# A change to a kernel

A Trainium2 kernel in raw Bass. Each change is traced through the code before it is run; then its result is given, and at the end why.

## The inputs

From the reference program:

~~~python
D_MODEL = 1024
BATCH = 1
SEQ = 1024
DEPTH = 1
CHUNK = 64
PLE_DIM = 256
EPS = 1e-6
LRU_WIDTH = D_MODEL // 2
LRU_BLOCKS = 8
LRU_BLOCK = LRU_WIDTH // LRU_BLOCKS
CONV_WIDTH = 4
LRU_C = 8.0
N_Q_HEADS = 8
N_KV_HEADS = 2
HEAD_DIM = 64
Q_GROUP = N_Q_HEADS // N_KV_HEADS
WINDOW = 128
WINDOW_CHUNKS = WINDOW // CHUNK
ATTN_WIDTH = N_Q_HEADS * HEAD_DIM
KV_WIDTH = N_KV_HEADS * HEAD_DIM
MIX_WIDTH = LRU_WIDTH + ATTN_WIDTH
IN_WIDTH = 2 * LRU_WIDTH + ATTN_WIDTH + 2 * KV_WIDTH
D_FF = 4 * D_MODEL
NEG_INF = -1e30
kernel_name = "hymba_rglru_swa_sink_alibi_block"
_drawn_inputs = setup_inputs
def setup_inputs(seed: int = 0) -> dict:
    key = jax.random.key(seed)
    ks = jax.random.split(key, 24)
    f32 = jnp.float32
    def nrm(k, shape, scale):
        return jax.random.normal(k, shape, f32) * scale
    def gain(k, shape):
        return 1.0 + 0.05 * jax.random.normal(k, shape, f32)
    a0 = jax.random.uniform(ks[10], (DEPTH, LRU_WIDTH), f32, 0.9, 0.999)
    base = a0 ** (1.0 / LRU_C)
    lam = jnp.log(base) - jnp.log1p(-base)
    return {
        "x": nrm(ks[0], (BATCH, SEQ, D_MODEL), 1.0),
        "p": nrm(ks[1], (DEPTH, BATCH, SEQ, PLE_DIM), 1.0),
        "g_mix": gain(ks[2], (DEPTH, D_MODEL)),
        "w_in": nrm(ks[3], (DEPTH, D_MODEL, IN_WIDTH), D_MODEL ** -0.5),
        "w_conv": nrm(ks[4], (DEPTH, CONV_WIDTH, LRU_WIDTH), CONV_WIDTH ** -0.5),
        "b_conv": nrm(ks[5], (DEPTH, LRU_WIDTH), 0.02),
        "w_lru_a": nrm(ks[6], (DEPTH, LRU_BLOCKS, LRU_BLOCK, LRU_BLOCK), LRU_BLOCK ** -0.5),
        "b_lru_a": nrm(ks[7], (DEPTH, LRU_WIDTH), 0.02),
        "w_lru_i": nrm(ks[8], (DEPTH, LRU_BLOCKS, LRU_BLOCK, LRU_BLOCK), LRU_BLOCK ** -0.5),
        "b_lru_i": nrm(ks[9], (DEPTH, LRU_WIDTH), 0.02),
        "lru_lambda": lam,
        "sinks": nrm(ks[11], (DEPTH, N_Q_HEADS), 0.5),
        "g_lru_out": gain(ks[12], (DEPTH, LRU_WIDTH)),
        "g_attn_out": gain(ks[13], (DEPTH, ATTN_WIDTH)),
        "w_out": nrm(ks[14], (DEPTH, MIX_WIDTH, D_MODEL), MIX_WIDTH ** -0.5),
        "g_ffn": gain(ks[15], (DEPTH, D_MODEL)),
        "w_ff1": nrm(ks[16], (DEPTH, D_MODEL, D_FF), D_MODEL ** -0.5),
        "w_ff2": nrm(ks[17], (DEPTH, D_FF, D_MODEL), D_FF ** -0.5),
        "g_ple": gain(ks[18], (DEPTH, D_MODEL)),
        "w_ple_gate": nrm(ks[19], (DEPTH, D_MODEL, D_MODEL), D_MODEL ** -0.5),
        "w_ple_proj": nrm(ks[20], (DEPTH, PLE_DIM, D_MODEL), PLE_DIM ** -0.5),
        "g_final": gain(ks[21], (D_MODEL,)),
    }
def setup_inputs(seed=0):
    import zlib
    import numpy as np
    out = dict(_drawn_inputs(seed))
    spreads = {}
    factors = {'b_lru_a': 21.369, 'b_lru_i': 8.0, 'g_ple': 25.929}
    for name, (base, spread) in spreads.items():
        noise = np.random.default_rng([zlib.crc32(name.encode()), seed]).standard_normal(out[name].shape)
        drawn = base * np.exp(spread * noise) if base else spread * noise
        out[name] = __import__('jax').numpy.asarray(drawn.astype(out[name].dtype))
    for name, factor in factors.items():
        out[name] = (out[name] * factor).astype(out[name].dtype)
    return out
~~~

## The kernel

This version passes the check below. Parts that the changes do not touch are left out, as marked.

~~~python
from contextlib import ExitStack
import numpy as np
import concourse.bass as bass
from concourse import mybir
F32 = mybir.dt.float32
F32R = mybir.dt.float32r
ALU = mybir.AluOpType
ACT = mybir.ActivationFunctionType
AX = mybir.AxisListType
P = 128
SEQ = 1024
D = 1024
# ... lines 13 to 15 left out
LT = LRU // P
ATT = D // 2
HD = 64
NQ, NKV = 8, 2
CHUNK = 64
KVW = NKV * HD
# ... lines 22 to 50 left out
FIRST_FF = ((1, 2, 0, 3), (4, 5, 1, 2))
GATE_AT = [7, 10, 13, 16]
# ... lines 53 to 83 left out
SUM_BANKS = (0, 1, 3, 2)
# ... lines 85 to 93 left out
for _name, _n in (("g_mix", KD), ("w_conv", 4 * LT), ("b_conv", LT), ("b_lru_a", LT), ("b_lru_i", LT),
                  ("lru_lambda", LT), ("g_lru_out", LT), ("g_attn_out", LT), ("g_ffn", KD), ("g_ple", KD),
                  ("g_final", KD), ("sinks", 8)):
    VEC[_name] = slice(sum(v.stop - v.start for v in VEC.values()), sum(v.stop - v.start for v in VEC.values()) + _n)
NVEC = sum(v.stop - v.start for v in VEC.values())
def build(nc, x, p, vectors, gates_w, w_in, w_out, w_ff1, w_ff2, w_ple_gate, w_ple_proj, alibi, out):
    ctx = ExitStack()
    with ctx:
        KB = 1024
        base = -(-(nc.sbuf_base) // 32) * 32
        def at(name, offset, shape, dt=F32):
            return nc.alloc_sbuf_tensor_at(name, shape, dt, offset=base + offset)
        def sem(name):
            return ctx.enter_context(nc.semaphore(name))
        XT, HH, HL, WH, WL, ST = 0, 32 * KB, 64 * KB, 96 * KB, 112 * KB, 128 * KB
        T, Y, G, Q = 144 * KB, 160 * KB, 176 * KB, 192 * KB
        KV = 208 * KB
        xT = at("xT", XT, [P, KD, SEQ])
        h_hi = at("h_hi", HH, [P, KD, SEQ], F32R)
        h_lo = at("h_lo", HL, [P, KD, SEQ], F32R)
        w_hi = at("w_hi", WH, [P, 2, PIECE], F32R)
# ... lines 115 to 120 stand in the diff
        lru_i = at("lru_i", T + 4 * KB, [P, SEQ])
        lru_u = at("lru_u", T + 8 * KB, [P, SEQ])
        lane = at("lane", T + 12 * KB, [P, LT + 1, SEQ])
        gl = at("gl", G, [P, LT, SEQ])
        r_lru = at("r_lru", G + 12 * KB, [P, SEQ])
        qT = at("qT", Q, [P, SEQ // CHUNK, LT, CHUNK])
        kT = at("kT", KV, [P, PAD + SEQ])
        vT = at("vT", KV + 4 * (PAD + SEQ), [P, PAD + SEQ])
        v_first = at("v_first", T + 8 * KB, [P, SEQ // CHUNK // 2, P])
        v_second = at("v_second", Y + 12 * KB, [P, SEQ // CHUNK // 2, P])
        prob = at("prob", G, [P, 2, 1024])
        probT = at("probT", G + 8 * KB, [P, 1024])
        bias = at("bias", G + 12 * KB, [P, 512])
        r_ffn = at("r_ffn", ST + 3 * 4 * HP, [P, SEQ])
        raw = ((at("raw00", G, [P, LT, HALF]), at("raw01", T, [P, LT, HALF])),
               (at("raw10", T + 8 * KB, [P, LT, HALF]), at("raw11", Q, [P, LT, HALF])))
        usq = at("usq", KV + 4 * (PAD + SEQ), [P, 2, HALF])
        u22 = at("u22", Y + 12 * KB, [P, 2, HALF])
        w1_raw = (at("w1_raw0", WL + 8 * KB, [P, PIECE]), at("w1_raw1", WL, [P, PIECE]))
        slot_at = (WH + 8 * KB, WH + 12 * KB, ST, ST + 4 * KB, ST + 8 * KB, Y, Y + 4 * KB)
        slot_hi = [at(f"slot_hi{i}", o, [P, LT, P], F32R)[:, :, :] for i, o in enumerate(slot_at)]
        slot_lo = [at(f"slot_lo{i}", o + 2 * KB, [P, LT, P], F32R)[:, :, :] for i, o in enumerate(slot_at)]
        s2_raw = at("s2_raw", slot_at[1] + 2 * KB, [P, LT, P])[:, :, :]
        s4_raw = at("s4_raw", Y + 8 * KB, [P, LT, P])[:, :, :]
        s1_raw = at("s1_raw", Y + 10 * KB, [P, LT, P])[:, :, :]
        w2_set = at("w2_set", WH, [P, 2, D])
        late_set = [at(f"late_set{i}", HL + 8 * KB * i, [P, 2, D]) for i in range(len(LATE_SETS))]
        ring_at = (WL + 8 * KB, WL, WH + 8 * KB, WH, T, T + 8 * KB, G, G + 8 * KB, Y, Y + 8 * KB, Q, Q + 8 * KB)
        left_hi = [at(f"left_hi{i}", o, [P, HALF], F32R) for i, o in enumerate(ring_at)]
        left_lo = [at(f"left_lo{i}", o + 2 * KB, [P, HALF], F32R) for i, o in enumerate(ring_at)]
        left_raw = [at(f"left_raw{i}", o + 2 * KB, [P, HALF]) for i, o in enumerate(ring_at)]
        right_hi = [at(f"right_hi{i}", o + 4 * KB, [P, HALF], F32R) for i, o in enumerate(ring_at)]
        right_lo = [at(f"right_lo{i}", o + 6 * KB, [P, HALF], F32R) for i, o in enumerate(ring_at)]
        right_raw = [at(f"right_raw{i}", o + 6 * KB, [P, HALF]) for i, o in enumerate(ring_at)]
# ... lines 155 to 162 left out
        t_hi = {1: at("t1_hi", G + 8 * KB, [P, LT, HALF], F32R), 2: at("t2_hi", T, [P, LT, HALF], F32R),
                3: h_hi[:, 0:LT, 0:HALF], 4: at("t4_hi", Q + 8 * KB, [P, LT, HALF], F32R)}
        t_lo = {1: at("t1_lo", G, [P, LT, HALF], F32R), 2: at("t2_lo", T + 8 * KB, [P, LT, HALF], F32R),
                3: h_lo[:, 0:LT, 0:HALF], 4: at("t4_lo", Q, [P, LT, HALF], F32R)}
# ... lines 167 to 169 left out
        pT = at("pT", T + 8 * KB, [P, 2, SEQ])
        pT_hi = at("pT_hi", T, [P, 2, SEQ], F32R)
        pT_lo = at("pT_lo", T + 8 * KB, [P, 2, SEQ], F32R)
        pw_hi = at("pw_hi", G + 8 * KB, [P, PIECE], F32R)
# ... lines 174 to 176 left out
        gt = at("gt", Q, [P, 2, HALF])
        r_fin = at("r_fin", KV, [P, SEQ])
        sq2 = at("sq2", Q + 4 * KB, [P, RING, HALF])
        acc2 = at("acc2", KV + 4 * (PAD + SEQ), [P, SEQ])
        total_lo = at("total_lo", T + 4 * KB, [P, SEQ], F32R)
        lru_total_hi = at("lru_total_hi", Y + 12 * KB, [P, SEQ], F32R)
        att_total_hi = at("att_total_hi", T + 12 * KB, [P, SEQ], F32R)
# ... lines 184 to 190 left out
                            ("esink", [P, 2, 8]), ("den", [P, 2, 8])):
            small[name] = at(name, at_byte, shape)
            if name == "r_mix":
                mix_total_hi = at("mix_total_hi", at_byte, shape, F32R)
            at_byte += -(-4 * int(np.prod(shape[1:])) // 32) * 32
        r_mix, ident, ones, vec = (small[n] for n in ("r_mix", "ident", "ones", "vec"))
        relu = at("relu", KV + 2 * 4 * (PAD + SEQ), [P, 2, HALF])
        ones_r = at("ones_r", at_byte, [P, P], F32R)
        nsink, eps, lam = (small[n] for n in ("nsink", "eps", "lam"))
        nmax, smax, esink, den = (small[n] for n in ("nmax", "smax", "esink", "den"))
        (v_mix, v_conv, v_bconv, v_ba, v_bi, v_lam, v_lru, v_att, v_ffn, v_ple, v_fin, sink) = (
            vec[:, VEC[n]] for n in VEC)
        c_tanh, c_exp = lam[:, 4, :], lam[:, 5, :]
        bank = [ctx.enter_context(nc.psum_tensor(f"bank{i}", [P, HALF], F32)) for i in range(8)]
        x_in = [sem(f"x_in{i}") for i in range(8)]
        stage_in = [sem(f"stage_in{i}") for i in range(STAGES)]
        vec_in, gatew_in, bias_in, p_in = sem("vec_in"), sem("gatew_in"), sem("bias_in"), sem("p_in")
        pw_in, pw_high, pw_ready, pp_kept = sem("pw_in"), sem("pw_high"), sem("pw_ready"), sem("pp_kept")
        last_square = sem("last_square")
        first_w_in, first_x_in, third_x_in, last_done = (
            sem(n) for n in ("first_w_in", "first_x_in", "third_x_in", "last_done"))
# ... lines 212 to 217 stand in the diff
        main_done, gates_done, ss_done, vt_done, s_done, pt_done, o_done, ff1_done, gate_done, ple_done = (
            sem(n) for n in ("main_done", "gates_done", "ss_done", "vt_done", "s_done", "pt_done", "o_done",
                             "ff1_done", "gate_done", "ple_done"))
        w_high, h_high, sq_done, rms_done, lam_exp, gates_sig, lru_tanh, lru_exp, lru_root = (
            sem(n) for n in ("w_high", "h_high", "sq_done", "rms_done", "lam_exp", "gates_sig", "lru_tanh",
                             "lru_exp", "lru_root"))
        gelu_done, vt_read, exp_done, pt0_read, pp_high, gate_sig, x_scaled = (
            sem(n) for n in ("gelu_done", "vt_read", "exp_done", "pt0_read", "pp_high", "gate_sig", "x_scaled"))
        dve_chain, lam_abs, lam_ready, h_ready, main_free, conv_done, lru_m2, state_done = (
            sem(n) for n in ("dve_chain", "lam_abs", "lam_ready", "h_ready", "main_free", "conv_done", "lru_m2",
                             "state_done"))
        y_done, y_normed, s_read, max_done, den_done, pt1_read, o_read, pads_ready = (
            sem(n) for n in ("y_done", "y_normed", "s_read", "max_done", "den_done", "pt1_read", "o_read",
                             "pads_ready"))
        att_normed, ffn_scaled, ffn_high, ffn_ready = (
            sem(n) for n in ("att_normed", "ffn_scaled", "ffn_high", "ffn_ready"))
        w1_in = (sem("w1_in0"), sem("w1_in1"))
        w1_high, w1_split, s_made, prod_done = (sem(n) for n in ("w1_high", "w1_split", "s_made", "prod_done"))
        w2_in, w2_made, w2_spilled = (sem(n) for n in ("w2_in", "w2_made", "w2_spilled"))
        late_in, late_made = sem("late_in"), sem("late_made")
        p1_read, p5_read, u2_made, c22_made, c12_made, c21_made = (
            sem(n) for n in ("p1_read", "p5_read", "u2_made", "c22_made", "c12_made", "c21_made"))
        u_scaled, u_squared, u_summed = sem("u_scaled"), sem("u_squared"), sem("u_summed")
        spilled_b22, spilled_t12, spilled_b21, spilled_b11 = (
            sem(n) for n in ("spilled_b22", "spilled_t12", "spilled_b21", "spilled_b11"))
        r_banked, t_banked, step_done = sem("r_banked"), sem("t_banked"), sem("step_done")
        ring_in = [sem(f"ring_in{i}") for i in range(8)]
        left_high, left_ready, right_high, right_ready = (
            sem(n) for n in ("left_high", "left_ready", "right_high", "right_ready"))
        t_made, t_high, t_ready = ({i: sem(f"{n}{i}") for i in (1, 2, 3, 4)} for n in ("t_made", "t_high", "t_ready"))
        fin_diagonal, fin_spread, fin_kept = (sem(n) for n in ("fin_diagonal", "fin_spread", "fin_kept"))
        y_added, pp_ready, gate_scaled, x_gated, fin_ready = (
            sem(n) for n in ("y_added", "pp_ready", "gate_scaled", "x_gated", "fin_ready"))
        def half(hf):
            return slice(hf * HALF, (hf + 1) * HALF)
# ... lines 253 to 282 left out
        def total_rest(eng, n):
            src, hi, lo = total_parts(n)
            eng.wait_ge(total_high, SPLIT_SUMS.index(n) + 1)
            eng.tensor_tensor(lo, src, hi, ALU.subtract).then_inc(total_low, 1)
# ... lines 287 to 294 left out
        def yl(j):
            return lane[:, j, :]
# ... lines 297 to 300 left out
        def by_chunk(ap):
            return ap.rearrange("p (c q) -> p c q", q=CHUNK)
        def slot(n):
            return n % 2
        def main_bank(g):
            if g < L0:
                if g < 8:
                    return bank[g], None
                return bank[g % IN_BANKS], g - 8 if g < 12 else g - IN_BANKS
            if g < A0:
                i = (g - L0) % OUT_BANKS
                if g - L0 < OUT_BANKS:
                    return bank[i], max(q for q in range(L0) if q % IN_BANKS == i)
                return bank[i], g - OUT_BANKS
            i = A_BANKS[(g - A0) % 4]
            if g - A0 < 4:
                return bank[i], max(q for q in range(L0, A0) if (q - L0) % OUT_BANKS == i) if i < OUT_BANKS else None
            return bank[i], g - 4
        def in_group(g):
            if g < 8:
                return (g % 4) // 2, g // 4, g % 2
            return g // 4, (g % 4) // 2, g % 2
        def gate_block(i, n):
            m = n ^ i
            return slice(m * HD, (m + 1) * HD)
        def place(s):
            return (s % 2, s // 2) if s < 4 else (s // 2, s % 2)
        def piece_free(eng, n):
            if n < 2:
                eng.wait_ge(main_done, 6 + 2 * n)
            elif n < IN_PIECES:
                eng.wait_ge(main_done, 4 * (n + 1))
            elif n < IN_PIECES + 2:
                eng.wait_ge(main_done, L0 + 8 * (n - IN_PIECES + 1))
            else:
                eng.wait_ge(main_done, A0 + 12 + 4 * (n - IN_PIECES - 2))
        def tokens(part):
            return slice(PARTS[part][0], sum(PARTS[part]))
        def span(n):
            return (half(n % 2), HALF) if n < SS_FIN else (tokens(n - SS_FIN), PARTS[n - SS_FIN][1])
        def ring_tile(ring, q):
            return ring[:, q % RING, :] if q < SQ_BY[SS_FIN] else ring[:, q % RING, 0:PARTS[LAST][1]]
        def result(k, part):
            return xT[:, k, tokens(part)]
        def cell(q):
            m, t = CELLS[q]
            first, width = GATE_TOKENS[t]
            return m, t, slice(first, first + width), width
        def scaled(k):
            return xT[:, k, tokens(LAST)]
# ... lines 351 to 374 left out
        block = ctx.enter_context(nc.Block())
        @block.sync
        def _(sp):
# ... lines 378 to 400 left out
            for n in range(2, IN_PIECES):
                load_piece(n, w_in, n)
                if n == 2:
                    sp.dma_start(gate_w[:, :, :, :], gates_w).then_inc(gatew_in, 16)
            load_piece(IN_PIECES, w_out, 0)
            sp.wait_ge(y_normed, LT)
            sp.dma_start(bias[:, :], alibi).then_inc(bias_in, 16)
# ... lines 408 to 472 left out
            def sp_block(b, u_before, w1_next, w2_out, w2_next, u_at):
                spill_b21((b[0] - 1, b[1], b[2]), u_before)
                if w1_next is not None:
                    sp.wait_ge(w1_split, at_block(b, PRODUCTS, -PRODUCTS))
                    load_w1(w1_next, b[0] % 2)
                if w2_out is not None:
                    spill_w2(b, w2_out)
                spill_b22(b, u_b22[u_at])
                if w2_out is not None:
# ... lines 482 to 550 left out
            for part in range(LAST):
                for pair in range(KD // 2):
                    k = 2 * pair
                    sp.wait_ge(out_ready[k], part + 1)
                    sp.wait_ge(out_ready[k + 1], part + 1)
                    sp.dma_start(out_tiles[:, k:k + 2, tokens(part)], result(slice(k, k + 2), part)
# ... lines 557 to 563 left out
            sp.wait_ge(last_done, 16 * (len(SP_STORES) + len(ACT_STORES)))
        @block.gpsimd
        def _(pool):
            pool.memset(ident[:, :], 0.0).then_inc(pool_chain, 1)
            pool.memset(ones[:, :], 1.0).then_inc(consts, 1)
            pool.memset(eps[:, :], EPS).then_inc(consts, 1)
            pool.wait_ge(pool_chain, 1)
            pool.affine_select(out=ident[:, :], in_=ident[:, :], compare_op=ALU.not_equal, fill=1.0,
                               base=0, pattern=[[-1, P]], channel_multiplier=1).then_inc(consts, 1)
            def low(s):
                n, h = place(s)
                pool.wait_ge(w_high, s + 1)
                o = h * HP
                lo, hi = w_lo[:, slot(n), o:o + HP], w_hi[:, slot(n), o:o + HP]
                pool.tensor_tensor(lo, stage[:, s % STAGES, :], hi, ALU.subtract).then_inc(w_split, 1)
            def sums(n, ring, total):
                for i in range(SQ_TILES[n]):
                    add_square(pool, n, i, ring, total)
            def probs(u):
                pool.wait_ge(den_done, u + 1)
                e = prob[:, u % 2, :].rearrange("p (b k) -> p b k", k=P)
                pool.tensor_tensor(e, e, den[:, u % 2, :].unsqueeze(2).to_broadcast([P, 8, P]),
# ... lines 586 to 591 stand in the diff
                total_rest(pool, n)
            pool.wait_ge(w_split, 2 * 7)
            low(2 * 7)
            low(2 * 7 + 1)
            for u in range(UNITS):
                if u == 3:
                    low(2 * 8)
                    low(2 * 8 + 1)
                probs(u)
                if u == 6:
                    low(2 * 9)
                    low(2 * 9 + 1)
                if u == UNITS - 3:
                    total_rest(pool, SS_ATT)
            low(2 * 10)
            low(2 * 10 + 1)
            sums(SS_FFN, sq, acc)
            total_rest(pool, SS_FFN)
            def w1_prepare(b, e, use):
                raw = w1_raw[e]
                a11, a21, a12, a22 = (w1_quarter(raw, q) for q in range(4))
                def low(i):
                    pool.wait_ge(w1_high, at_block(b, PRODUCTS, i + 1 - 2 * PRODUCTS))
                    pool.tensor_tensor(slot_lo[i], w1_left(raw, i), slot_hi[i], ALU.subtract).then_inc(w1_split, 1)
# ... lines 616 to 620 left out
                pool.tensor_tensor(a21, a11, a21, ALU.subtract).then_inc(s_made, 1)
# ... lines 622 to 624 left out
                pool.tensor_tensor(s2_raw, s1_raw, a11, ALU.subtract).then_inc(s_made, 1)
                pool.wait_ge(s_made, at_block(b, 4, -5))
                pool.tensor_tensor(s4_raw, a12, s2_raw, ALU.subtract).then_inc(s_made, 1)
# ... lines 628 to 638 left out
            for s in range(STEPS):
                o = ring_slot(s)
                pool.wait_ge(left_high, s + 1)
                pool.tensor_tensor(left_lo[o][:, :], left_raw[o][:, :], left_hi[o][:, :], ALU.subtract
# ... lines 643 to 673 left out
        @block.tensor
        def _(pe):
            def passes(o, whi, wlo, hh, hl, first, last, onto=False):
                pe.matmul(o, whi, hh, start=first, stop=False, skip_group_check=onto)
                pe.matmul(o, whi, hl, start=False, stop=False, skip_group_check=onto)
                return pe.matmul(o, wlo, hh, start=False, stop=last, skip_group_check=onto)
            def group(g, n, kt, m, hf, k_h, h_first, ready, middle=None):
# ... lines 681 to 683 left out
                if before is not None:
                    pe.wait_ge(main_free, before + 1)
                for k in range(kt):
# ... lines 687 to 690 left out
                    if h_first is not None:
                        pe.wait_ge(h_ready, h_first + k + 1)
                    if middle is not None and k == kt // 2:
# ... lines 694 to 697 left out
                    last = passes(o, sl[0], sl[1], hh, hl, k == 0, k == kt - 1)
                last.then_inc(main_done, 1)
            def first_half():
# ... lines 701 to 713 left out
                for s in range(4):
# ... lines 715 to 717 left out
                    for k in range(4 * h + (s == 0), 4 * h + 4):
                        if s == 0 and k == 2:
                            pe.wait_ge(w_split, 1)
                        if n == 0:
                            pe.wait_ge(h_ready, H_MIX + k + 1)
                        for m in range(2):
                            c = k * 256 + m * P
                            last = passes(bank[2 * n + m][:, :], w_hi[:, n, c:c + P], w_lo[:, n, c:c + P],
                                          h_hi[:, k, half(0)], h_lo[:, k, half(0)], k == 0, k == KD - 1)
                            if k == KD - 1:
                                last.then_inc(main_done, 1)
            def sum_rows(n, total, b):
                if n >= 1:
                    pe.wait_ge(rms_done, n)
                tok, width = span(n)
                if n in SPLIT_SUMS:
                    _, hi, lo = total_parts(n)
                    pe.wait_ge(ones_ready, 1)
                    pe.wait_ge(total_low, SPLIT_SUMS.index(n) + 1)
                    pe.matmul(bank[b][:, 0:width], ones_r[:, :], hi, start=True, stop=False)
                    pe.matmul(bank[b][:, 0:width], ones_r[:, :], lo, start=False, stop=True).then_inc(ss_done, 1)
                else:
                    pe.wait_ge(sq_used, SQ_BY[n])
# ... lines 741 to 760 stand in the diff
                if i >= 2:
                    pe.wait_ge(vt_read, i - 1)
                else:
                    pe.wait_ge(gates_sig, 16)
                for c in range(4 * i, 4 * i + 4):
                    last = pe.transpose(bank[6 + i % 2][:, (c % 4) * P:(c % 4 + 1) * P],
                                        vT[:, c * CHUNK:c * CHUNK + P], ident[:, :])
                last.then_inc(vt_done, 1)
            def scores(u):
                pe.wait_ge(main_free, IN_GROUPS - (0 if u >= UNITS // 2 else 2))
                if u >= 1:
                    pe.wait_ge(s_read, 2 * u)
                else:
                    pe.wait_ge(rms_done, SS_LRU + 2)
                for cp in range(2):
                    c = 2 * u + cp
                    for a in range(2):
                        for g in range(NKV):
                            r = slice(g * HD, (g + 1) * HD)
                            last = pe.matmul(bank[4 + g][:, (2 * cp + a) * P:(2 * cp + a + 1) * P],
                                             qT[r, c, 2 * a:2 * a + 2, :].rearrange("p a q -> p (a q)"),
                                             kT[r, c * CHUNK:c * CHUNK + P], start=True, stop=True)
                            if cp == 1 and a == 1:
                                last.then_inc(s_done, 1)
            def turn_p(u):
                pe.wait_ge(p_ready, u + 1)
                for g in range(NKV):
# ... lines 788 to 791 left out
                    for i in range(4):
                        last = pe.transpose(bank[6 + g][:, i * P:(i + 1) * P],
                                            prob[:, u % 2, (4 * g + i) * P:(4 * g + i + 1) * P], ident[:, :])
                    last.then_inc(pt_done, 1)
            def values(u):
# ... lines 797 to 804 left out
                for cp in range(2):
                    v, c = v_win(2 * u + cp)
                    for g in range(NKV):
                        last = pe.matmul(value_bank(u)[g * HD:(g + 1) * HD, cp * 256:(cp + 1) * 256],
                                         v[:, c, g * HD:(g + 1) * HD],
                                         probT[:, g * 512 + cp * 256:g * 512 + (cp + 1) * 256],
                                         start=True, stop=True)
                last.then_inc(o_done, 1)
# ... lines 813 to 817 left out
            for g in range(4, IN_GROUPS):
# ... lines 819 to 824 left out
                if g - 1 in GATE_AT:
                    middle = lambda: gates(GATE_AT.index(g - 1))
# ... lines 827 to 860 left out
            def product(b, i):
# ... lines 862 to 870 left out
                for k in range(LT):
                    last = passes(o, slot_hi[i][:, k, :], slot_lo[i][:, k, :], hh[:, k, :], hl[:, k, :],
                                  i < 4 and k == 0, k == LT - 1, i >= 4)
                last.then_inc(prod_done, 1)
            pe.wait_ge(rms_done, SS_ATT + 2)
            for b in range(PLAIN):
                pe.wait_ge(w_split, 2 * (FF_FIRST + b + 1))
                for hf in range(2):
# ... lines 879 to 882 left out
                    for k, m in [(k, m) for k in range(KD) for m in range(2)]:
# ... lines 884 to 887 left out
                        last = passes(bank[FIRST_FF[b][2 * hf + m]][:, :], w_hi[:, n, c:c + P], w_lo[:, n, c:c + P],
                                      h_hi[:, k, half(hf)], h_lo[:, k, half(hf)], k == 0, k == KD - 1)
                        if k == KD - 1:
                            last.then_inc(ff1_done, 1)
# ... lines 892 to 908 left out
            for s in range(STEPS):
# ... lines 910 to 917 left out
                for m in range(LT):
# ... lines 919 to 921 left out
                    last = passes(bank[4 * (i % 2) + SUM_BANKS[m]][:, :], left_hi[o][:, m * P:(m + 1) * P],
                                  left_lo[o][:, m * P:(m + 1) * P], right_hi[o][:, :], right_lo[o][:, :], n == 0,
                                  n == FF_BLOCKS - 1)
                last.then_inc(step_done, 1)
            pe.wait_ge(y_added, ADDS_BY[5])
            sum_rows(SS_PLE, acc2, 7)
            def gate(q, middle=None):
# ... lines 929 to 935 left out
                for i, k in enumerate(PLE_ORDER[t > 0]):
# ... lines 937 to 940 left out
                    if middle is not None and i == 1:
                        middle()
                    c = k * 256 + (m % 2) * P
                    last = passes(o, w_hi[:, slot(n), c:c + P], w_lo[:, slot(n), c:c + P],
                                  h_hi[:, k, tok], h_lo[:, k, tok], i == 0, i == KD - 1)
                last.then_inc(gate_done, 1)
            def project(j, m, tok, width):
# ... lines 948 to 961 left out
                for k in range(2):
                    c = k * D + m * P
                    last = passes(o[:, 0:width], pw_hi[:, c:c + P], pw_lo[:, c:c + P],
                                  pT_hi[:, k, tok], pT_lo[:, k, tok], k == 0, k == 1)
                last.then_inc(ple_done, 1)
# ... lines 967 to 985 left out
            def column_sums(c, src, first, last):
                return pe.matmul(bank[FIN_BANKS[c]][:, 0:1], src[:, c * P:(c + 1) * P], ones[:, 0:1], start=first, stop=last)
# ... lines 988 to 1002 left out
        @block.scalar
        def _(act):
            def high(s):
# ... lines 1006 to 1009 left out
                act.activation(hi, stage[:, s % STAGES, :], ACT.Copy).then_inc(w_high, 1)
            def stage_count(s):
                return 16 * (s // STAGES + 1)
            def split_high(i, src, scale, k, hf):
# ... lines 1014 to 1016 left out
                if scale is None:
                    act.activation(dst, src, ACT.Copy).then_inc(h_high, 1)
                else:
                    act.activation(dst, src, ACT.Copy, scale=scale).then_inc(h_high, 1)
# ... lines 1021 to 1027 left out
            def total_head(n):
                src, hi, _ = total_parts(n)
                act.wait_ge(sq_used, SQ_BY[n])
                act.activation(hi, src, ACT.Copy).then_inc(total_high, 1)
            def root(n, b, dst, width):
                act.wait_ge(ss_done, n + 1)
                tok, cols = span(n)
                act.activation(dst[:, tok], bank[b][:, 0:cols], ACT.Sqrt, bias=eps[:, 0:1],
# ... lines 1036 to 1041 left out
            act.activation(w_hi[:, 0, 0:QP], stage[:, 0, 0:QP], ACT.Copy).then_inc(first_high, 1)
# ... lines 1043 to 1054 left out
            act.activation(w_hi[:, 0, QP:HP], stage[:, 0, QP:HP], ACT.Copy).then_inc(w_high, 1)
            mix_high(2, 0)
            mix_square(0, 0)
            mix_high(3, 0)
            high(1)
            for k in range(1, 4):
                mix_square(k, 0)
            mix_high(4, 0)
            high(2)
            mix_high(5, 0)
            mix_square(4, 0)
            mix_high(6, 0)
            mix_square(5, 0)
            mix_high(7, 0)
            high(3)
            mix_square(6, 0)
            mix_square(7, 0)
            for k in range(KD):
                mix_high(k, 1)
                mix_square(k, 1)
                if k == 1:
                    act.activation(ones_r[:, :], ones[:, :], ACT.Copy).then_inc(ones_ready, 1)
                    total_head(SS_MIX)
            root(SS_MIX, 7, r_mix, D)
            total_head(SS_MIX + 1)
# ... lines 1080 to 1104 stand in the diff
                    piece_free(act, n - 2)
                    high(2 * n)
                    high(2 * n + 1)
                if g in GATE_AT:
                    lru_gates(GATE_AT.index(g))
                if g - 1 in GATE_AT:
                    j = GATE_AT.index(g - 1)
                    act.wait_ge(lru_m2, j + 1)
                    act.activation(lru_u[:, :], lru_u[:, :], ACT.Sqrt).then_inc(lru_root, 1)
                if g in (14, 17):
                    for j in (2 * (g == 17), 2 * (g == 17) + 1):
                        act.wait_ge(main_free, 12 if g == 14 else 16)
                        act.activation(gl[:, j, :], gl[:, j, :], ACT.Gelu_apprx_tanh).then_inc(gelu_done, 1)
                if g in (20, 21):
                    hf = g - 20
                    act.wait_ge(state_done, LT)
                    for j in range(LT):
                        act.wait_ge(y_done, j + 1)
                        square(SQ_BY[SS_LRU + hf] - 4 + j, sq, yl(j)[:, half(hf)])
                if g == 22:
                    total_head(SS_LRU)
                    total_head(SS_LRU + 1)
                if g in (23, 24):
                    root(SS_LRU + g - 23, 5, r_lru, LRU)
                if 22 <= g < 26:
                    i = g - 22
                    act.wait_ge(vt_done, i + 1)
                    act.wait_ge(state_done, LT)
                    v, c = v_win(4 * i)
                    act.activation(v[:, c:c + 4, :], bank[6 + i % 2][:, :].rearrange("p (c d) -> p c d", d=P), ACT.Copy
                                   ).then_inc(vt_read, 1)
            def exps(u):
                act.wait_ge(max_done, u + 1)
                for i in range(8):
                    e = prob[:, u % 2, i * P:(i + 1) * P]
                    act.activation(e, e, ACT.Exp, bias=nmax[:, u % 2, i:i + 1],
                                   accum_out=den[:, u % 2, i:i + 1]).then_inc(exp_done, 1)
                act.activation(esink[:, u % 2, :], smax[:, u % 2, :], ACT.Exp).then_inc(exp_done, 1)
            def lru_high(hf):
                act.wait_ge(main_done, IN_GROUPS - 2 + 2 * hf)
                for j in range(LT):
                    act.wait_ge(y_normed, 4 * hf + j + 1)
                    split_high(H_LRU + 4 * hf + j, yl(j)[:, half(hf)], None, j, hf)
# ... lines 1148 to 1154 left out
            for u in range(UNITS):
# ... lines 1156 to 1158 left out
                act.activation(probT[:, 0:512], bank[6][:, :], ACT.Copy).then_inc(pt0_read, 1)
                if u == 0:
                    lru_high(1)
                if u == UNITS - 1:
                    act.wait_ge(pt_done, 2 * UNITS)
                    act.activation(probT[:, 512:1024], bank[7][:, :], ACT.Copy).then_inc(pt1_read, 1)
# ... lines 1165 to 1189 left out
            def ffn_split(k, hf):
# ... lines 1191 to 1193 left out
                act.activation(h_hi[:, k, half(hf)], xT[:, k, half(hf)], ACT.Copy, scale=v_ffn[:, k:k + 1]
                               ).then_inc(ffn_high, 1)
            def ffn_scale(k, hf):
# ... lines 1197 to 1199 left out
                act.activation(raw_h(k, hf), xT[:, k, half(hf)], ACT.Copy, scale=v_ffn[:, k:k + 1]
# ... lines 1201 to 1263 left out
            def t_high_part(i, tiles=range(LT)):
                for k in tiles:
# ... lines 1266 to 1270 left out
                    act.activation(t_hi[i][:, k, :], t_raw[i][:, k, :], ACT.Copy).then_inc(t_high[i], 1)
# ... lines 1272 to 1279 left out
                    act.activation(bank[T_BANKS[n % 2]][:, :], t_hi[i][:, k, :], ACT.Copy).then_inc(t_banked, 1)
            def w1_high_part(b, e, use, i):
# ... lines 1282 to 1287 left out
                act.activation(slot_hi[i], w1_left(w1_raw[e], i), ACT.Copy).then_inc(w1_high, 1)
            def embedding_high(i):
                if i < 4:
                    act.wait_ge(p_in, 16)
                    act.activation(pT_hi[:, i % 2, half(i // 2)], pT[:, i % 2, half(i // 2)], ACT.Copy
                                   ).then_inc(pp_high, 1)
                else:
                    act.wait_ge(pw_in, 32)
                    o = slice((i - 4) * HP, (i - 3) * HP)
                    act.activation(pw_hi[:, o], pw_raw[:, o], ACT.Copy).then_inc(pw_high, 1)
            def first_bank(b):
                act.wait_ge(prod_done, at_block(b, PRODUCTS, 1 - 2 * PRODUCTS))
                act.wait_ge(u_scaled, at_block(b, 4, 0))
                act.activation(late[:, 1, :], bank[0][:, :], ACT.Copy).then_inc(p1_read, 1)
# ... lines 1302 to 1314 left out
            def step_high(s):
                o = ring_slot(s)
                act.wait_ge(ring_in[RING_SEM[o]], 32 * RING_COUNT[s])
                act.activation(left_hi[o][:, :], left_raw[o][:, :], ACT.Copy).then_inc(left_high, 1)
                act.activation(right_hi[o][:, :], right_raw[o][:, :], ACT.Copy).then_inc(right_high, 1)
# ... lines 1320 to 1331 left out
            for hf in range(2):
                act.activation(bank[4 + hf][:, :], r_ffn[:, half(hf)], ACT.Copy).then_inc(r_banked, 1)
# ... lines 1334 to 1359 left out
            def keep(m):
                act.wait_ge(ple_done, m + 1)
                act.activation(kept[:, m, :], bank[4 + m % 4][:, :], ACT.Copy).then_inc(pp_kept, 1)
# ... lines 1363 to 1389 left out
            def sigmoid(q):
                act.wait_ge(gate_scaled, q + 1)
                g = gt[:, q % 2, 0:cell(q)[3]]
                act.activation(g, g, ACT.Sigmoid).then_inc(gate_sig, 1)
# ... lines 1394 to 1398 left out
            def final_scale(k):
# ... lines 1400 to 1404 left out
                act.activation(scaled(k), x_k, ACT.Copy, scale=v_fin[:, k:k + 1]).then_inc(x_scaled, 1)
# ... lines 1406 to 1425 left out
            for c in range(LAST_HALVES):
                act.wait_ge(ss_done, SS_FIN + LAST + c + 1)
                act.activation(fin_column(c), bank[FIN_BANKS[c]][:, 0:1], ACT.Sqrt, bias=eps[:, 0:1], scale=1.0 / D
# ... lines 1429 to 1432 left out
            act.activation(r_fin[:, tokens(LAST)], bank[7][:, 0:PARTS[LAST][1]], ACT.Copy).then_inc(fin_kept, 1)
# ... lines 1434 to 1438 left out
        @block.vector
        def _(dve):
# ... lines 1441 to 1445 left out
            def split_low(i, src, scale, k, hf):
# ... lines 1447 to 1450 left out
                if scale is None:
                    dve.tensor_tensor(o, src, hi, ALU.subtract).then_inc(h_ready, 1)
                else:
                    dve.scalar_tensor_tensor(out=o, in0=src, scalar=scale, in1=hi, op0=ALU.mult,
                                             op1=ALU.subtract).then_inc(h_ready, 1)
            def w_low(s):
# ... lines 1457 to 1460 left out
                dve.tensor_tensor(w_lo[:, slot(n), o:o + HP], stage[:, s % STAGES, :], w_hi[:, slot(n), o:o + HP],
                                  ALU.subtract).then_inc(w_split, 1)
# ... lines 1463 to 1497 left out
            def conv(j):
                dve.wait_ge(main_free, 5 + j if j < 2 else 8)
                if j >= 1:
                    dve.wait_ge(conv_done, j)
                o, x_j = yl(j), lx(j)
                link(dve.tensor_scalar(o, x_j, v_conv[:, 12 + j:13 + j], v_bconv[:, j:j + 1], ALU.mult, ALU.add))
                for s in (1, 2, 3):
# ... lines 1505 to 1509 left out
                    else:
                        ins.then_inc(conv_done, 1)
            def decays(j):
# ... lines 1513 to 1519 left out
                dve.wait_ge(conv_done, j + 1)
                dve.wait_ge(gates_done, 4 * j + 4)
                link(dve.tensor_tensor(yl(j), lru_i[:, :], yl(j), ALU.mult))
            def states(j):
                dve.wait_ge(lru_root, j + 1)
                link(dve.tensor_tensor(yl(j), yl(j), lru_u[:, :], ALU.mult))
                dve.tensor_tensor_scan(yl(j), lru_r[:, :], yl(j), 0.0, ALU.mult, ALU.add).then_inc(state_done, 1)
# ... lines 1527 to 1532 left out
            dve.tensor_tensor(w_lo[:, 0, 0:QP], stage[:, 0, 0:QP], w_hi[:, 0, 0:QP], ALU.subtract
# ... lines 1534 to 1539 left out
            dve.tensor_tensor(w_lo[:, 0, QP:HP], stage[:, 0, QP:HP], w_hi[:, 0, QP:HP], ALU.subtract
# ... lines 1541 to 1576 left out
            def multiply_y(j):
                dve.wait_ge(gelu_done, j + 1)
                dve.wait_ge(state_done, j + 1)
                dve.tensor_tensor(yl(j), yl(j), gl[:, j, :], ALU.mult).then_inc(y_done, 1)
            def norm_y(hf):
                for j in range(LT):
                    dve.wait_ge(sq_done, SQ_BY[SS_LRU + hf] - 3 + j)
                    dve.scalar_tensor_tensor(out=yl(j)[:, half(hf)], in0=yl(j)[:, half(hf)],
                                             scalar=v_lru[:, j:j + 1], in1=r_lru[:, half(hf)],
                                             op0=ALU.mult, op1=ALU.mult).then_inc(y_normed, 1)
            def low_y(hf):
                for j in range(LT):
                    dve.wait_ge(y_normed, 4 * hf + j + 1)
                    split_low(H_LRU + 4 * hf + j, yl(j)[:, half(hf)], None, j, hf)
            def softmax_front(u):
# ... lines 1592 to 1594 left out
                for g in range(NKV):
                    dve.wait_ge(s_done, 2 * u + g + 1)
                    dve.scalar_tensor_tensor(
                        out=s[:, g * 512:(g + 1) * 512].rearrange("p (c k) -> p c k", c=2),
                        in0=bank[4 + g][:, :].rearrange("p (c k) -> p c k", c=2), scalar=HD ** -0.5,
                        in1=bias[:, g * 256:(g + 1) * 256].unsqueeze(1).to_broadcast([P, 2, 256]),
# ... lines 1601 to 1626 left out
            for g in range(8, IN_GROUPS - 2):
                evac(g)
                if g - 1 in GATE_AT:
                    decays(GATE_AT.index(g - 1))
                if g - 2 in GATE_AT:
                    states(GATE_AT.index(g - 2))
# ... lines 1633 to 1636 left out
                if g + 1 in GATE_AT and g + 1 < GATE_AT[-1]:
                    conv(GATE_AT.index(g + 1) + 1)
# ... lines 1639 to 1714 left out
            def ffn_low(k, hf):
                dve.wait_ge(ffn_high, KD * hf + k + 1)
                dve.scalar_tensor_tensor(out=h_lo[:, k, half(hf)], in0=xT[:, k, half(hf)], scalar=v_ffn[:, k:k + 1],
                                         in1=h_hi[:, k, half(hf)], op0=ALU.mult, op1=ALU.subtract
# ... lines 1719 to 1753 left out
            def sum_t3(b):
                dve.wait_ge(u_squared, at_block(b, 4, 2))
                dve.wait_ge(u_squared, at_block(b, 4, 1))
                dve.tensor_tensor(u22[:, 1, :], u22[:, 0, :], bank[6][:, :], ALU.subtract).then_inc(u_summed, 1)
            def sum_t1(b):
                dve.wait_ge(u_squared, at_block(b, 4, 3))
                dve.tensor_tensor(usq[:, 0, :], bank[6][:, :], late[:, 0, :], ALU.subtract).then_inc(u_summed, 1)
# ... lines 1761 to 1763 left out
            def sum_t4(b):
                dve.wait_ge(u_squared, at_block(b, 4, 4))
                dve.wait_ge(u_summed, at_block(b, 4, 3))
                dve.tensor_tensor(relu[:, 1, :], bank[6][:, :], usq[:, 1, :], ALU.subtract).then_inc(u_summed, 1)
            def t_make(i, k):
                n11, n12, n21, n22 = (raw[0][1][:, k, :], raw[0][0][:, k, :], raw[1][1][:, k, :], raw[1][0][:, k, :])
                if i == 3:
                    dve.wait_ge(ffn_scaled, LT + k + 1)
                    ins = dve.tensor_tensor(t_raw[3][:, k, :], n22, n12, ALU.subtract)
                elif i == 1:
                    dve.wait_ge(ffn_ready, k + 1)
                    dve.wait_ge(ffn_scaled, KD + k + 1)
                    ins = dve.tensor_tensor(t_raw[1][:, k, :], n12, n11, ALU.subtract)
                elif i == 2:
                    dve.wait_ge(ffn_ready, LT + k + 1)
                    dve.wait_ge(t_made[1], k + 1)
                    ins = dve.tensor_tensor(t_raw[2][:, k, :], n22, t_raw[1][:, k, :], ALU.subtract)
                else:
                    dve.wait_ge(ffn_ready, KD + LT + k + 1)
                    dve.wait_ge(t_made[2], k + 1)
                    ins = dve.tensor_tensor(t_raw[4][:, k, :], n21, t_raw[2][:, k, :], ALU.subtract)
                ins.then_inc(t_made[i], 1)
            def t_low(i, k):
# ... lines 1787 to 1791 left out
                dve.tensor_tensor(t_lo[i][:, k, :], t_raw[i][:, k, :], hi, ALU.subtract).then_inc(t_ready[i], 1)
# ... lines 1793 to 1795 left out
            def w2_sum(w, i, made):
                a11, a21, a12, a22 = (w2_quarter(w, 0, 0), w2_quarter(w, 1, 0), w2_quarter(w, 0, 1),
                                      w2_quarter(w, 1, 1))
                out, one, other, op = ((a22, a21, a22, ALU.add), (a21, a11, a21, ALU.subtract),
                                       (a11, a22, a11, ALU.subtract), (a12, a12, a11, ALU.subtract))[i]
                dve.tensor_tensor(out, one, other, op).then_inc(made, 1)
            def hidden(b, sums=True, last=False):
# ... lines 1803 to 1837 left out
                if last:
# ... lines 1839 to 1848 left out
                if not last:
# ... lines 1850 to 1854 left out
                if last:
# ... lines 1856 to 1861 left out
            def right_low(s):
                o = ring_slot(s)
                dve.wait_ge(right_high, s + 1)
                dve.tensor_tensor(right_lo[o][:, :], right_raw[o][:, :], right_hi[o][:, :], ALU.subtract
# ... lines 1866 to 1874 left out
            def embedding_low(i):
                if i < 4:
                    k, hf = i % 2, i // 2
                    dve.wait_ge(pp_high, i + 1)
                    dve.tensor_tensor(pT_lo[:, k, half(hf)], pT[:, k, half(hf)], pT_hi[:, k, half(hf)],
                                      ALU.subtract).then_inc(pp_ready, 1)
                else:
                    o = slice((i - 4) * HP, (i - 3) * HP)
                    dve.wait_ge(pw_high, i - 3)
                    dve.tensor_tensor(pw_lo[:, o], pw_raw[:, o], pw_hi[:, o], ALU.subtract).then_inc(pw_ready, 1)
# ... lines 1885 to 1970 left out
            def out_tile(k, part):
                dve.scalar_tensor_tensor(out=result(k, part), in0=xT[:, k, tokens(part)], scalar=v_fin[:, k:k + 1],
                                         in1=r_fin[:, tokens(part)], op0=ALU.mult, op1=ALU.mult
# ... lines 1974 to 2025 left out
def kernel(**inputs):
# ... lines 2027 to 2034 left out
    heads = np.arange(ATT).reshape(NKV, NQ // NKV, HD).transpose(1, 0, 2).ravel()
# ... lines 2036 to 2040 left out
    for i, n in enumerate(("w_lru_a", "w_lru_i")):
        for j in range(LT):
            for b in range(2):
                gates_w[b * HD:(b + 1) * HD, i, j, b * HD:(b + 1) * HD] = f[n][0, 2 * j + b]
    sinks = f["sinks"][0].reshape(NKV, 1, 2, 2).repeat(2, axis=1).transpose(3, 0, 1, 2).reshape(2, 1, 8).repeat(
        HD, axis=1).reshape(P, 8)
# ... lines 2047 to 2061 left out
    head = (4 * np.arange(2)[None, :, None] + 2 * np.arange(2)[None, None, :]
            + np.repeat(np.arange(2), HD)[:, None, None])
# ... lines 2064 to 2073 left out
~~~

## The check

Each version is built for the chip and then run in the instruction-level simulator with its race detector on. The run must end, and the outputs must be finite and agree with the reference within bounds. A version can fail by a data race, a semaphore race, a deadlock, NaN or inf, wrong values, a read of memory that it has not written, or a refusal by the build. The simulator fills memory that was never written with NaN and refuses most reads of bytes that still belong to an earlier tile. The race detector takes semaphore waits and drains, with what follows from them, as order. Queue order serves between TensorE's matmuls and transposes, except in the row-tile case below; on another engine it does not order a compute instruction's write after an earlier compute instruction's read, whatever the distance. It also counts as data races, when nothing orders them, two engines on one PSUM bank and 32-partition quadrant, reads included; two matmuls from different row tiles of one tiling mode into one bank and quadrant; and two Pool instructions in which different Q7 cores both read or both write the same 16 partitions, the cores being counted from each operand's start partition. A wait on an engine's compute instruction covers its earlier compute instructions. Most reads of SBUF or PSUM bytes last written under another tensor's name are refused, padding included.

## Change 1, to the kernel above

~~~diff
--- before.py
+++ after.py
@@ -115,6 +115,10 @@
         w_lo = at("w_lo", WL, [P, 2, PIECE], F32R)
         stage = at("stage", ST, [P, STAGES, HP])
         gate_w = at("gate_w", Q, [P, 2, LT, P])
+        gate_lo = at("gate_lo", Q, [P, 2, LT, P], F32R)
+        gate_hi = at("gate_hi", Q + 4 * KB, [P, 2, LT, P], F32R)
+        y_hi = at("y_hi", Q + 8 * KB, [P, SEQ], F32R)
+        y_lo = at("y_lo", Q + 12 * KB, [P, SEQ], F32R)
         sq = at("sq", T, [P, RING, HALF])
         acc = at("acc", T + 4 * KB, [P, SEQ])
         lru_r = at("lru_r", T, [P, SEQ])
@@ -212,6 +216,8 @@
         first_high, first_low = sem("first_high"), sem("first_low")
         out_ready = [sem(f"out_ready{k}") for k in range(KD)]
         out_done = [sem(f"out_done{pair}") for pair in range(KD // 2)]
+        gatew_high, gatew_low = sem("gatew_high"), sem("gatew_low")
+        conv_high, conv_low = sem("conv_high"), sem("conv_low")
         ones_ready, total_high, total_low = sem("ones_ready"), sem("total_high"), sem("total_low")
         consts, w_split, sq_used, p_ready, pool_chain = (
             sem(n) for n in ("consts", "w_split", "sq_used", "p_ready", "pool_chain"))
@@ -586,6 +592,14 @@
                                    ALU.mult).then_inc(p_ready, 1)
             for n in (SS_MIX, SS_MIX + 1):
                 total_rest(pool, n)
+            pool.wait_ge(gatew_high, 1)
+            pool.tensor_tensor(gate_lo[:, :, :, :], gate_w[:, :, :, :], gate_hi[:, :, :, :], ALU.subtract
+                               ).then_inc(gatew_low, 1)
+            for j in range(LT):
+                pool.wait_ge(conv_high, j + 1)
+                if j >= 1:
+                    pool.wait_ge(gates_done, 4 * j)
+                pool.tensor_tensor(y_lo[:, :], yl(j), y_hi[:, :], ALU.subtract).then_inc(conv_low, 1)
             sums(SS_LRU, sq, acc)
             sums(SS_LRU + 1, sq, acc)
             for n in (SS_LRU, SS_LRU + 1):
@@ -741,20 +755,23 @@
                     pe.matmul(bank[b][:, 0:width], ones[:, :], total[:, tok], start=True, stop=True
                               ).then_inc(ss_done, 1)
             def gates(j):
-                pe.wait_ge(gatew_in, 16)
-                pe.wait_ge(conv_done, j + 1)
+                pe.wait_ge(gatew_low, 1)
+                pe.wait_ge(conv_low, j + 1)
                 for hf in range(2):
                     for i in range(2):
                         if j >= 1:
                             pe.wait_ge(gates_sig, 4 * (j - 1) + 2 * hf + i + 1)
                         else:
                             pe.wait_ge(main_free, 8)
-                    for i in range(2):
+                    for w_part, y_part, at_end in ((gate_hi, y_hi, False), (gate_hi, y_lo, False),
+                                                   (gate_lo, y_hi, True)):
                         for n in range(2):
                             block = gate_block(0, n)
-                            last = pe.matmul(bank[4 + 2 * hf + i][gate_block(i, n), :], gate_w[block, i, j, block],
-                                             yl(j)[block, half(hf)], start=True, stop=True)
-                        last.then_inc(gates_done, 1)
+                            last = pe.matmul(bank[4 + 2 * hf + n][:, :], w_part[block, :, j, block],
+                                             y_part[block, half(hf)], start=w_part is gate_hi and y_part is y_hi,
+                                             stop=at_end)
+                            if at_end:
+                                last.then_inc(gates_done, 1)
             def turn_v(i):
                 pe.wait_ge(main_free, 4 * 4 + 4)
                 pe.wait_ge(pads_ready, 2)
@@ -1080,25 +1097,31 @@
             root(SS_MIX + 1, 7, r_mix, D)
             act.wait_ge(lam_abs, 1)
             act.activation(lam[:, 1, :], lam[:, 0, :], ACT.Exp, scale=-1.0).then_inc(lam_exp, 1)
+            act.wait_ge(gatew_in, 16)
+            act.activation(gate_hi[:, :, :, :], gate_w[:, :, :, :], ACT.Copy).then_inc(gatew_high, 1)
+            def conv_split(j):
+                act.wait_ge(conv_done, j + 1)
+                if j >= 1:
+                    act.wait_ge(gates_done, 4 * j)
+                act.activation(y_hi[:, :], yl(j), ACT.Copy).then_inc(conv_high, 1)
+            conv_split(0)
             def lru_gates(j):
                 if j >= 1:
                     act.wait_ge(state_done, j)
                 for hf in range(2):
                     for i, (dst, bv) in enumerate(((lru_r, v_ba), (lru_i, v_bi))):
-                        act.wait_ge(gates_done, 4 * j + 2 * hf + i + 1)
-                        if i == 0:
-                            act.activation(dst[:, half(hf)], bank[4 + 2 * hf][:, :], ACT.Sigmoid,
-                                           bias=bv[:, j:j + 1]).then_inc(gates_sig, 1)
-                        else:
-                            act.activation(dst[gate_block(0, 0), half(hf)], bank[5 + 2 * hf][gate_block(1, 0), :],
-                                           ACT.Sigmoid, bias=bv[gate_block(0, 0), j:j + 1])
-                            act.activation(dst[gate_block(0, 1), half(hf)], bank[5 + 2 * hf][gate_block(1, 1), :],
-                                           ACT.Sigmoid, bias=bv[gate_block(0, 1), j:j + 1]).then_inc(gates_sig, 1)
+                        act.wait_ge(gates_done, 4 * j + 2 * hf + 2)
+                        act.activation(dst[gate_block(0, 0), half(hf)], bank[4 + 2 * hf][gate_block(0, i), :],
+                                       ACT.Sigmoid, bias=bv[gate_block(0, 0), j:j + 1])
+                        act.activation(dst[gate_block(0, 1), half(hf)], bank[5 + 2 * hf][gate_block(0, i), :],
+                                       ACT.Sigmoid, bias=bv[gate_block(0, 1), j:j + 1]).then_inc(gates_sig, 1)
                 act.wait_ge(lam_ready, 1)
                 act.wait_ge(gates_sig, 4 * j + 4)
                 act.activation(lru_u[:, :], lru_r[:, :], ACT.Tanh, scale=c_tanh[:, j:j + 1]).then_inc(lru_tanh, 1)
                 act.wait_ge(lru_tanh, j + 1)
                 act.activation(lru_r[:, :], lru_r[:, :], ACT.Exp, scale=c_exp[:, j:j + 1]).then_inc(lru_exp, 1)
+                if j + 1 < LT:
+                    conv_split(j + 1)
             for g in range(IN_GROUPS):
                 if g % 4 == 0 and g >= 4:
                     n = g // 4 + 1
~~~

### Trace

1. Hunks in order.
   - SBUF: `gate_lo` at Q (the bytes of `gate_w`), `gate_hi` at Q+4K, `y_hi` at Q+8K, `y_lo` at Q+12K, all F32R.
   - Semaphores: `gatew_high`, `gatew_low`, `conv_high`, `conv_low`.
   - Pool: one subtraction for the gate weights and four for y, placed before `sums(SS_LRU, ...)`.
   - PE `gates(j)`: three F32R passes over row blocks n, output on all 128 partitions of `bank[4 + 2 * hf + n]`; the waits on `gatew_in` and `conv_done` become `gatew_low` and `conv_low`.
   - Act: `gate_hi` copy, `conv_split(0)` before the g loop, `conv_split(j + 1)` at the end of `lru_gates(j)`; two half-partition sigmoids per gate.

2. Sizes. `gate_w` is 2·4·128·4 = 4096 bytes, so `gate_hi` starts exactly at its end. `y_hi` and `y_lo` are 1024·4 = 4096 bytes each and end at Q+16K = KV. None of the four overlap except the intended `gate_lo`/`gate_w`. No space is added beyond Q. The printed list has about 155 semaphores; four more stay under the 256 on the core, of which some are reserved.

3. Is the math of `gates` right? For n=0, `block` is 0:64. The stationary operand `w_part[0:64, :, j, 0:64]` has 64 partitions and 2·64 = 128 columns: gate a, then gate i. Output partitions 0:64 of bank 4+2hf hold gate a for channels 0:64, and 64:128 hold gate i. For n=1, bank 5+2hf holds the same for channels 64:128. Act reads `bank[4 + 2 * hf][gate_block(0, i), :]`, and `gate_block(0, i)` is partitions 64i to 64i+63, into `dst[0:64]` with bias rows 0:64; bank 5+2hf goes to `dst[64:128]`. That is the right mapping. Off-diagonal weight blocks are never used.

4. Accumulation. For each bank the passes are hi·hi (`start` true), hi·lo, lo·hi (`stop` true). n alternates inside a pass but selects another bank, so neither `start` clears the other group's bits. The Trainium skill's PSUM page says `first_mm` clears only its own bank in the written quadrants. The omitted lo·lo product is of second order, as in `passes`.

5. Row tiles. Rows 0:64 write banks 4 and 6 only; rows 64:128 write banks 5 and 7 only. No bank takes two row tiles, for any j. The later `scores` uses bank 4+g with rows of g, the same pairing. The stationary operand's strided columns are two later dims on one partition start, a legal access pattern shape by the SBUF page; whether the builder asks for a flattened view is not printed.

6. Counts. `gates_done` rises on the last pass for n=0 and n=1: 2 per hf, 4 per j. Act waits `4 * j + 2 * hf + 2`: 2 and 4 for j=0, 10 and 12 for j=2, 14 and 16 for j=3. Both banks of that hf are therefore complete before a read. The sigmoids raise `gates_sig` once per (hf, i), on the second of each pair; the first is earlier on Act and covered. PE for j=1 waits 1 and 2 before banks 4 and 5, then 3 and 4 before banks 6 and 7. Value 2 means both gates of hf 0 have left both banks. For j=0, `main_free` 8 covers banks 4 to 7. Act on 4/5 beside PE on 6/7 is bank-disjoint.

7. Weight split. DMA writes `gate_w`; Act waits `gatew_in` 16, writes `gate_hi`; Pool waits `gatew_high` 1, reads both and writes `gate_lo` element for element over `gate_w`. Act's read of `gate_w` is finished by then. Nobody reads `gate_w` later, and PE reads `gate_lo` under its own name after `gatew_low` 1. Pool works only in SBUF, each core on its own partitions.

8. y split, j=0 to 3. `conv_split(j)` waits `conv_done` j+1, and `gates_done` 4j before rewriting `y_hi`. That value means PE has ended round j-1, which itself waited `conv_low` j, so Pool's read of the old `y_hi` is over too. Pool waits `conv_high` j+1 and `gates_done` 4j before rewriting `y_lo`. PE's `conv_low` j+1 implies `conv_high` j+1. Closed for every round.

9. Could DVE overwrite `yl(j)` while Act or Pool reads it? `decays(j)` waits `gates_done` 4j+4, which follows `conv_low` j+1, which follows both reads. `conv(j+1)` writes `yl(j+1)`, another lane slot. Closed.

10. Does `qT` land on the new tensors too early? `qT` fills Q to Q+16K, formerly shared with `gate_w` only in its first 4K. `turn_v` waits `main_free` 20 for v, and gelu uses groups up to 16, so groups 16 to 19 are k and v and q starts at group 20. DVE runs `decays(3)` at g=17 with a wait on `gates_done` 16, ahead of evac(20). That wait covers every PE read of `gate_*` and `y_*` and, through it, the Act and Pool writes. The wider footprint is ordered.

11. Deadlock, start. Act waits `conv_done` 1 before its loop, so before `high(4)` and `high(5)`. `conv(0)` needs `main_free` 5, hence groups 0 to 4; their weights are halves 0 to 3, already split high, and h for both halves and both roots are also earlier on Act. Would DVE meet `w_low(4)` before `conv(0)`? The deciding lines are left out. The thresholds `5 + j` fit a call right after evac(4) and evac(5), whereas `high(4)` needs `main_done` 6. No printed line closes a cycle.
   The `gatew_in` load follows `load_piece(2)`, which reuses stages consumed by splits already issued.

12. Deadlock, later. `conv_split(1)` on Act at g=7 needs `conv_done` 2, whose DVE call precedes g=8. `conv_split(2)` at Act g=10 needs `conv(2)` at DVE g=9, after states(0), whose `lru_root` 1 is made at Act g=8. `conv_split(3)` at Act g=13 needs `conv(3)` at DVE g=12, after states(1), whose root comes at Act g=11. PE needs `conv_low` 2, 3, 4 in groups 11, 14, 17, each after the Act split of g=7, 10, 13. Pool's loop ends before the squares of g=20. No cycle.

13. Added in-place neighbours: Tanh still waits `gates_sig` 4j+4, covering all eight half sigmoids; Exp waits `lru_tanh`; `lru_gates(j)` waits `state_done` j before rewriting `lru_r` and `lru_i`. The next y copy touches none of these.

14. Weighing: the riskiest access is the use of Q+4K to Q+16K under `qT`, closed by `decays(3)` waiting `gates_done` 16. What remains is the unseen DVE order around `conv(0)` and the builder's view of the two-block stationary operand. The forecast is a pass.

Verdict before the run: it passes the check (chance of passing: 82 in 100).

### Result

The version was refused by the build.

~~~text
AssertionError: matmul: the stationary operand (lhsT) lowers to [[1024, 64], [512, 2], [1, 64]], which must be a [K, M] pattern with exactly one free dimension (got 3 dims including the partition dim); slice or rearrange lhsT so its free dims merge (the compiler back end: "RHS AP can only have one free dimension")
  line 846, in _: group(g, n, KD, m, hf, 0, H_MIX + KD if g == 4 else None, g >= 8 and g % 4 == 0, middle)
  line 708, in group: middle()
  line 843, in <lambda>: middle = lambda: gates(GATE_AT.index(g - 1))
  line 770, in gates: last = pe.matmul(bank[4 + 2 * hf + n][:, :], w_part[block, :, j, block],
~~~

## Why change 1 failed

Another version passed the same check. Against the failing version (the hunks that bear on the fault; 2 others are left out):

~~~diff
--- before.py
+++ after.py
@@ -115,8 +115,8 @@
         w_lo = at("w_lo", WL, [P, 2, PIECE], F32R)
         stage = at("stage", ST, [P, STAGES, HP])
         gate_w = at("gate_w", Q, [P, 2, LT, P])
-        gate_lo = at("gate_lo", Q, [P, 2, LT, P], F32R)
-        gate_hi = at("gate_hi", Q + 4 * KB, [P, 2, LT, P], F32R)
+        gate_hi = at("gate_hi", Q + 4 * KB, [P, LT, 2 * HD], F32R)
+        gate_lo = at("gate_lo", Q + 6 * KB, [P, LT, 2 * HD], F32R)
         y_hi = at("y_hi", Q + 8 * KB, [P, SEQ], F32R)
         y_lo = at("y_lo", Q + 12 * KB, [P, SEQ], F32R)
         sq = at("sq", T, [P, RING, HALF])
@@ -329,6 +329,11 @@
         def gate_block(i, n):
             m = n ^ i
             return slice(m * HD, (m + 1) * HD)
+        def gate_pair(part, n):
+            return part[gate_block(0, n), :, :].rearrange("p j (i c) -> p j i c", i=2)
+        def gate_source(n):
+            block = gate_block(0, n)
+            return gate_w[block, :, :, block].rearrange("p i j c -> p j i c")
         def place(s):
             return (s % 2, s // 2) if s < 4 else (s // 2, s % 2)
         def piece_free(eng, n):
@@ -592,9 +597,13 @@
                                    ALU.mult).then_inc(p_ready, 1)
             for n in (SS_MIX, SS_MIX + 1):
                 total_rest(pool, n)
-            pool.wait_ge(gatew_high, 1)
-            pool.tensor_tensor(gate_lo[:, :, :, :], gate_w[:, :, :, :], gate_hi[:, :, :, :], ALU.subtract
-                               ).then_inc(gatew_low, 1)
+            for n in range(2):
+                pool.wait_ge(gatew_high, n + 1)
+                if n >= 1:
+                    pool.wait_ge(gatew_low, n)
+                pool.tensor_tensor(gate_pair(gate_lo, n), gate_source(n), gate_pair(gate_hi, n), ALU.subtract
+                                   ).then_inc(gatew_low, 1)
+            pool.wait_ge(gatew_low, 2)
             for j in range(LT):
                 pool.wait_ge(conv_high, j + 1)
                 if j >= 1:
@@ -767,7 +776,7 @@
                                                    (gate_lo, y_hi, True)):
                         for n in range(2):
                             block = gate_block(0, n)
-                            last = pe.matmul(bank[4 + 2 * hf + n][:, :], w_part[block, :, j, block],
+                            last = pe.matmul(bank[4 + 2 * hf + n][:, :], w_part[block, j, :],
                                              y_part[block, half(hf)], start=w_part is gate_hi and y_part is y_hi,
                                              stop=at_end)
                             if at_end:
@@ -1098,13 +1107,13 @@
             act.wait_ge(lam_abs, 1)
             act.activation(lam[:, 1, :], lam[:, 0, :], ACT.Exp, scale=-1.0).then_inc(lam_exp, 1)
             act.wait_ge(gatew_in, 16)
-            act.activation(gate_hi[:, :, :, :], gate_w[:, :, :, :], ACT.Copy).then_inc(gatew_high, 1)
+            for n in range(2):
+                act.activation(gate_pair(gate_hi, n), gate_source(n), ACT.Copy).then_inc(gatew_high, 1)
             def conv_split(j):
                 act.wait_ge(conv_done, j + 1)
                 if j >= 1:
                     act.wait_ge(gates_done, 4 * j)
                 act.activation(y_hi[:, :], yl(j), ACT.Copy).then_inc(conv_high, 1)
-            conv_split(0)
             def lru_gates(j):
                 if j >= 1:
                     act.wait_ge(state_done, j)
~~~

The message names the stationary operand `w_part[block, :, j, block]` in `gates`. `gate_hi` and `gate_lo` kept the layout `[P, 2, LT, P]`: a row is 2·4·128 = 1024 elements, the gate index steps 4·128 = 512, and the block spans 64 elements of step 1. Taking both gates at once therefore gives `[[1024, 64], [512, 2], [1, 64]]`. The two free dimensions would merge only if the outer step were 64, and it is 512. The deciding rule comes from the message: lhsT must be `[K, M]` with exactly one free dimension.

The old `gate_w[block, i, j, block]` fixed `i`, so one free dimension of 64 was left.

The passing version declares both parts as `[P, LT, 2 * HD]`. `w_part[block, j, :]` then lowers to `[[512, 64], [1, 128]]`, with both gates' columns adjacent. `gate_source` and `gate_pair` move the strided gathering into the Act copy and the Pool subtraction, one row block at a time, and the check accepted those operands. This cures the fault: the same 128 columns reach the matmul in a pattern that it takes.

On a chip. The build refuses this version, so no program exists and nothing reaches a chip.

The trace in hindsight. Step 5 went wrong. It wrote that the strided columns were "two later dims on one partition start, a legal access pattern shape by the SBUF page". That page, "SBUF — State Buffer", settles which dimension carries the partitions. The step then set the question aside as the builder's view, and step 14 repeated it as a remainder without working out the pattern.

The steps 512 and 1 follow from the printed shape. The printed code also hinted at the rule: `scores` flattens its stationary operand with `.rearrange("p a q -> p (a q)")`, and the removed gate matmul fixed `i`. Steps 3 and 4 argued the mapping and the accumulation of a matmul that cannot be built.

Step 2's "about 155 semaphores" is an estimate without a count. The ordering arguments of steps 7 to 13 are not run for the failing version.

To carry over. When a change widens a matmul's stationary slice to cover an extra index, write out its lowered steps and counts and check that the free dimensions merge into one; in this case the outer step had to equal the inner count of 64 and was 512.
